# A change to a kernel

A Trainium2 kernel in Tile for eight cores. Each change is traced through the code before it is run; then its result is given, and at the end why.

## The inputs

From the reference program:

~~~python
D_MODEL = 2048
BATCH = 1
SEQ = 256
DEPTH = 2
N_MIXERS = 2
EPS = 1e-6
CHUNK = 128
GMLP_WIDTH = D_MODEL
GMLP_GROUP = 128
GMLP_GROUPS = GMLP_WIDTH // GMLP_GROUP
HEAD_DIM = 128
HEADS_PER_GROUP = D_MODEL // 256
DILATION_CONFIGS = ((128, 1), (512, 4), (2048, 16))
N_DIL = len(DILATION_CONFIGS)
ATTN_WIDTH = HEADS_PER_GROUP * HEAD_DIM
QKV_WIDTH = 3 * N_DIL * ATTN_WIDTH
ROT_DIM = HEAD_DIM // 4
ROPE_THETA = 500000.0
FFN_DIM = 5632
CONV_WIDTH = 3
kernel_name = "hybrid_gmlp_dilated_attn_convffn"
_drawn_inputs = setup_float32
def setup_float32(seed: int = 0) -> dict:
    key = jax.random.key(0)
    ks = jax.random.split(key, 24)
    n_a = (DEPTH + 1) // 2
    n_b = DEPTH // 2
    f32 = jnp.float32
    def dense(k, shape, fan_in):
        return jax.random.normal(k, shape, f32) * (fan_in ** -0.5)
    def gain(k, shape):
        return 1.0 + 0.02 * jax.random.normal(k, shape, f32)
    return {
        "x": jax.random.normal(ks[0], (BATCH, SEQ, D_MODEL), f32),
        "a_ln": gain(ks[1], (n_a, D_MODEL)),
        "a_w_in": dense(ks[2], (n_a, D_MODEL, 2 * GMLP_WIDTH), D_MODEL),
        "a_sgu_ln_g": gain(ks[3], (n_a, GMLP_WIDTH)),
        "a_sgu_ln_b": 0.02 * jax.random.normal(ks[4], (n_a, GMLP_WIDTH), f32),
        "a_w_s": dense(ks[5], (n_a, GMLP_GROUPS, CHUNK, CHUNK), CHUNK),
        "a_b_s": gain(ks[6], (n_a, GMLP_GROUPS, CHUNK)),
        "a_w_out": dense(ks[7], (n_a, GMLP_WIDTH, D_MODEL), GMLP_WIDTH),
        "b_ln": gain(ks[8], (n_b, D_MODEL)),
        "b_w_qkv": dense(ks[9], (n_b, D_MODEL, QKV_WIDTH), D_MODEL),
        "b_w_o": dense(ks[10], (n_b, ATTN_WIDTH, D_MODEL), ATTN_WIDTH),
        "ffn_ln": gain(ks[11], (DEPTH, D_MODEL)),
        "ffn_w_gate": dense(ks[12], (DEPTH, D_MODEL, FFN_DIM), D_MODEL),
        "ffn_w_up": dense(ks[13], (DEPTH, D_MODEL, FFN_DIM), D_MODEL),
        "ffn_conv_w": dense(ks[14], (DEPTH, CONV_WIDTH, FFN_DIM), CONV_WIDTH),
        "ffn_conv_b": 0.02 * jax.random.normal(ks[15], (DEPTH, FFN_DIM), f32),
        "ffn_w_down": dense(ks[16], (DEPTH, FFN_DIM, D_MODEL), FFN_DIM),
        "final_ln": gain(ks[17], (D_MODEL,)),
    }
def setup_float32(seed=0):
    import zlib
    import numpy as np
    out = dict(_drawn_inputs(seed))
    spreads = {}
    factors = {'a_ln': 3.035,
     'a_sgu_ln_g': 7.091,
     'a_sgu_ln_b': 6.998,
     'a_b_s': 4.583,
     'b_ln': 8.0,
     'ffn_ln': 3.277,
     'ffn_conv_b': 4.669,
     'final_ln': 2.82}
    for name, (base, spread) in spreads.items():
        noise = np.random.default_rng([zlib.crc32(name.encode()), seed]).standard_normal(out[name].shape)
        drawn = base * np.exp(spread * noise) if base else spread * noise
        out[name] = __import__('jax').numpy.asarray(drawn.astype(out[name].dtype))
    for name, factor in factors.items():
        out[name] = (out[name] * factor).astype(out[name].dtype)
    return out
def setup_inputs():
    return {k: jnp.asarray(v).astype(jnp.bfloat16) for k, v in setup_float32(0).items()}
~~~

## The kernel

This version passes the check below.

~~~python
import heapq
import numpy as np
import ml_dtypes
import concourse.bass as bass
from concourse import mybir
BF = mybir.dt.bfloat16
FH = mybir.dt.float16
F32 = mybir.dt.float32
ALU = mybir.AluOpType
ACT = mybir.ActivationFunctionType
AX = mybir.AxisListType
G8 = [list(range(8))]
ALL = ("core_a", "core_b", "hbm")
NEG = -1.0e30
def input_shard_spec():
    return {
        "a_sgu_ln_g": (None, ALL),
        "a_sgu_ln_b": (None, ALL),
        "a_w_s": (None, ALL, None, None),
        "a_b_s": (None, ALL, None),
        "a_w_out": (None, None, ALL),
        "b_ln": (None, ALL),
        "b_w_o": (None, None, ALL),
        "ffn_ln": (None, ALL),
        "ffn_w_gate": (None, None, ALL),
        "ffn_w_up": (None, None, ALL),
        "ffn_conv_w": (None, None, ALL),
        "ffn_conv_b": (None, ALL),
        "ffn_w_down": (None, ALL, None),
    }
def _consts():
    q = np.arange(128)[:, None]
    k = np.arange(128)[None, :]
    allow = [
        q >= k,
        (q >= k) & ((q - k) % 4 == 0),
        (q >= k) & ((q - k) % 16 == 0),
        k >= q,
        (q - k) % 4 == 0,
        (q - k) % 16 == 0,
    ]
    masks = np.concatenate([np.where(a, 0.0, NEG) for a in allow], axis=1)
    ident = np.eye(128)
    rot = np.zeros((128, 32))
    for i in range(16):
        rot[i + 16, i] = -1.0
        rot[i, i + 16] = 1.0
    cb = np.concatenate([masks, ident, rot], axis=1).astype(ml_dtypes.bfloat16)
    pos = np.arange(256, dtype=np.float32)
    inv = np.float32(500000.0) ** (-np.arange(0, 32, 2, dtype=np.float32) / np.float32(32))
    ang = (pos[:, None] * inv[None, :]).astype(np.float32)
    cs = np.zeros((32, 512), np.float32)
    cs[:16, :256] = np.cos(ang).T
    cs[16:, :256] = np.cos(ang).T
    cs[:16, 256:] = np.sin(ang).T
    cs[16:, 256:] = np.sin(ang).T
    tril = np.where(k >= q, 1.0, 0.0)
    p = np.arange(128)
    blk = (p[:, None] // 8 == p[None, :] // 8).astype(np.float32)
    cf = np.concatenate([np.eye(128), blk, tril], axis=1).astype(np.float32)
    return cb, cs.astype(np.float16), cf
class Sched:
    def __init__(self):
        self.clk = 0.0
        self.q = []
        self.n = 0
        self.busy = False
    def push(self, t, gen):
        self.n += 1
        heapq.heappush(self.q, (t, self.n, gen))
    def step(self, t, gen):
        self.busy = True
        d = next(gen, None)
        self.busy = False
        if d is not None:
            self.push(t + d, gen)
    def run_due(self):
        while self.q and self.q[0][0] <= self.clk:
            t, _, gen = heapq.heappop(self.q)
            self.step(t, gen)
    def adv(self, dt):
        self.clk += dt
        if not self.busy:
            self.run_due()
    def until(self, t):
        while self.q and self.q[0][0] <= t:
            self.clk = max(self.clk, self.q[0][0])
            t0, _, gen = heapq.heappop(self.q)
            self.step(t0, gen)
        self.clk = max(self.clk, t)
    def need(self, cond):
        while not cond():
            t, _, gen = heapq.heappop(self.q)
            self.clk = max(self.clk, t)
            self.step(t, gen)
    def drain(self):
        while self.q:
            t, _, gen = heapq.heappop(self.q)
            self.clk = max(self.clk, t)
            self.step(t, gen)
def kernel(tc, ins, outs):
    nc = tc.nc
    out = outs[0]
    cb_np, cs_np, cf_np = _consts()
    cb_d = nc.inline_tensor(cb_np, name="cb")
    cs_d = nc.inline_tensor(cs_np, name="cs")
    cf_d = nc.inline_tensor(cf_np, name="cf")
    pid = nc.sync.partition_id()
    from contextlib import ExitStack
    with ExitStack() as es:
        P = es.enter_context(tc.sbuf_pool(name="main", bufs=1))
        T2 = es.enter_context(tc.sbuf_pool(name="t2", bufs=2))
        PS = es.enter_context(tc.psum_pool(name="ps", bufs=6))
        PQ = es.enter_context(tc.psum_pool(name="pq", bufs=2))
        ET = mybir.EngineType
        es.enter_context(tc.manual_schedule(engines={ET.PE, ET.DVE, ET.Activation}))
        S = Sched()
        QD = 3.6
        LAT = [4.2]
        def mm(o, l, r, start, stop, cols, skip=True):
            nc.tensor.matmul(o, l, r, start=start, stop=stop, skip_group_check=skip)
            S.adv(cols * 0.000513)
        def spawn(gen):
            S.push(S.clk, gen)
            if not S.busy:
                S.run_due()
        xt = P.tile([128, 3, 2048], BF, name="xt", tag="wq")
        xo = P.tile([128, 2, 256], BF, name="xo")
        cb = P.tile([128, 928], BF, name="cbt")
        alr = P.tile([16, 128], BF, name="alr")
        cf = P.tile([128, 384], F32, name="cft")
        prm = P.tile([13, 704], BF, name="prm")
        bsB = P.tile([128, 2, 128], BF, name="bsB")
        ws = P.tile([128, 2, 128], BF, name="ws")
        gf = P.tile([128, 256], BF, name="gf")
        cs = P.tile([32, 512], FH, name="cst")
        nc.vector.memset(prm[:], 0.0)
        nc.sync.dma_start(out=xt[:, 0, :], in_=ins["x"][0, 0:128, :])
        nc.scalar.dma_start(out=cb[:, 768:928], in_=cb_d[:, 768:928])
        nc.scalar.dma_start(out=alr[:], in_=ins["a_ln"][0, :].rearrange("(t p) -> t p", p=128))
        nc.scalar.dma_start(out=cf[:], in_=cf_d[:, :])
        ident = cb[:, 768:896]
        idh = P.tile([128, 160], FH, name="idh")
        identh = idh[:, 0:128]
        identf = cf[:, 0:128]
        blk8 = cf[:, 128:256]
        flight = []
        def wload(out_ap, in_ap, depth=3):
            d = nc.sync.dma_start(out=out_ap, in_=in_ap)
            if len(flight) >= depth:
                tc.add_manual_dep(d.ins, flight[-depth].ins.name,
                                  mybir.DependencyInfo(mybir.DependencyClass.Sync, mybir.DependencyReason.DATA),
                                  reason="load pacing")
            flight.append(d)
        wA = P.tile([128, 12288], BF, name="wA", tag="wA")
        win = wA[:, 0:8192].rearrange("p (k n) -> p k n", n=512)
        wout = wA[:, 8192:12288].rearrange("p (k n) -> p k n", n=256)
        nc.gpsimd.dma_start(out=prm[8:9, 0:256], in_=ins["a_sgu_ln_g"][:, :])
        nc.gpsimd.dma_start(out=prm[9:10, 0:256], in_=ins["a_sgu_ln_b"][:, :])
        nc.gpsimd.dma_start(out=prm[11:13, 0:256], in_=ins["ffn_ln"][:, :])
        nc.gpsimd.dma_start(out=prm[10:11, 0:256], in_=ins["b_ln"][:, :])
        def act_params():
            nc.scalar.dma_start(out=ws[:], in_=ins["a_w_s"][0].rearrange("g t s -> t g s"))
            nc.scalar.dma_start(out=bsB[:], in_=ins["a_b_s"][0, :, :].partition_broadcast(128))
            nc.scalar.dma_start(out=prm[0:6, :], in_=ins["ffn_conv_w"][:, :, :].rearrange("l w c -> (l w) c"))
            nc.scalar.dma_start(out=prm[6:8, :], in_=ins["ffn_conv_b"][:, :])
        for part in (1, 0):
            for c in range(4):
                src = ins["a_w_in"][0, c * 512:(c + 1) * 512, bass.ds(pid * 256 + part * 2048, 256)]
                wload(win[:, c * 4:(c + 1) * 4, part * 256:(part + 1) * 256],
                      src.rearrange("(k p) n -> p k n", p=128), depth=4)
            if part == 1:
                nc.sync.dma_start(out=xt[:, 1, :], in_=ins["x"][0, 128:256, :])
                nc.sync.dma_start(out=xo[:], in_=ins["x"][0, :, bass.ds(pid * 256, 256)].rearrange(
                    "(h p) f -> p h f", p=128))
        for c in range(4):
            wload(wout[:, c * 4:(c + 1) * 4, :],
                  ins["a_w_out"][0, c * 512:(c + 1) * 512, :].rearrange("(k p) n -> p k n", p=128))
        def load_gu(l, views, order, depth=3):
            for j, c in order:
                    wv, k0 = views[c]
                    nm = ("ffn_w_gate", "ffn_w_up")[j]
                    wload(wv[:, k0:k0 + 2, j, :],
                          ins[nm][l, c * 256:(c + 1) * 256, :].rearrange("(k p) n -> p k n", p=128), depth=depth)
        def load_d(l, wv):
            for c in (5, 0, 1, 2, 3, 4):
                r0 = c * 128 if c < 5 else 576
                wload(wv[:, c, :], ins["ffn_w_down"][l, r0:r0 + 128, :], depth=2)
        wG = P.tile([128, 16 * 1408], BF, name="wG", tag="wG")
        gu0 = wG[:].rearrange("p (k two n) -> p k two n", two=2, n=704)
        gu0v = [(gu0, 2 * c) for c in range(8)]
        load_gu(0, gu0v, [(j, c) for j in range(2) for c in range(8)])
        wDt = P.tile([128, 6 * 2048], BF, name="wDt", tag="wD")
        wd0 = wDt[:].rearrange("p (k n) -> p k n", n=2048)
        load_d(0, wd0)
        nc.sync.dma_start(out=cb[:, 0:768], in_=cb_d[:, 0:768])
        nc.sync.dma_start(out=cs[:], in_=cs_d[:, :])
        nc.sync.dma_start(
            out=gf[:], in_=ins["final_ln"][:].rearrange("(c f) -> c f", c=8).partition_broadcast(16))
        wq = P.tile([128, 16, 9, 128], BF, name="wq", tag="wq")
        for sec in (3, 4, 5, 0, 1, 2, 6, 7, 8):
            for c in range(2):
                src = ins["b_w_qkv"][0, c * 1024:(c + 1) * 1024, bass.ds(pid * 128 + sec * 1024, 128)]
                wload(wq[:, c * 8:(c + 1) * 8, sec, :], src.rearrange("(k p) n -> p k n", p=128), depth=2)
        wo = P.tile([128, 8, 256], BF, name="wo")
        for c in range(2):
            wload(wo[:, c * 4:(c + 1) * 4, :],
                  ins["b_w_o"][0, c * 512:(c + 1) * 512, :].rearrange("(k p) n -> p k n", p=128))
        wA2 = P.tile([128, 12288], BF, name="wA2", tag="wA")
        gu1a = wA2[:, 0:8 * 1408].rearrange("p (k two n) -> p k two n", two=2, n=704)
        wD2 = P.tile([128, 6 * 2048], BF, name="wD2", tag="wD")
        gu1b = wD2[:, 0:8 * 1408].rearrange("p (k two n) -> p k two n", two=2, n=704)
        gu1v = [(gu1a, 2 * c) for c in range(4)] + [(gu1b, 2 * c) for c in range(4)]
        load_gu(1, gu1v, [(j, c) for c0 in (0, 4) for j in range(2) for c in range(c0, c0 + 4)])
        wG2 = P.tile([128, 16 * 1408], BF, name="wG2", tag="wG")
        wd1 = wG2[:, 0:6 * 2048].rearrange("p (k n) -> p k n", n=2048)
        load_d(1, wd1)
        warm = P.tile([128, 1], F32, name="warm")
        nc.vector.memset(warm[:], 0.0)
        nc.scalar.activation(warm[:], warm[:], ACT.Gelu_apprx_tanh)
        onesf = P.tile([128, 128], F32, name="onesf")
        nc.vector.memset(onesf[:], 1.0)
        onesb128 = P.tile([128, 128], BF, name="onesb128")
        nc.vector.memset(onesb128[:], 1.0)
        neghalf = P.tile([128, 1], F32, name="neghalf")
        nc.vector.memset(neghalf[:], -0.5)
        nc.vector.tensor_copy(idh[:], cb[:, 768:928])
        def rank_gather(stream, recv, send, repeat="R p f -> S p R f"):
            with tc.collective(replica_groups=G8, shared_outs=[recv], sems=1, stream=stream) as cc:
                inc = cc.remote_dma_broadcast_einops(recv, send, remote_sem=cc.sems[0], repeat=repeat)
                cc.wait_inc(cc.sems[0], inc, acquire=[recv])
        def rank_a2a(stream, recv, send, pat):
            with tc.collective(replica_groups=G8, shared_outs=[recv], sems=1, stream=stream) as cc:
                inc = cc.remote_dma_broadcast_einops(recv, send, remote_sem=cc.sems[0], rearrange=pat)
                cc.wait_inc(cc.sems[0], inc, acquire=[recv])
        def rsq(out_ap, in_ap, scale):
            nc.vector.tensor_scalar(out_ap, in_ap, scale, 1e-6, ALU.mult, ALU.add)
            nc.gpsimd.tensor_tensor(out_ap, out_ap, neghalf[:], ALU.pow)
        def p2(name):
            return T2.tile([128, 8, 128], FH, name=name, tag="p2", bufs=6)
        hT = [P.tile([128, 2, 128], F32, name=f"hT{h}") for h in range(2)]
        act = [P.tile([128, 6, 128], FH, name=f"act{h}") for h in range(2)]
        for h in range(2):
            nc.gpsimd.memset(act[h][0:64, 5, :], 0.0)
        class Cur:
            def __init__(self):
                self.g = [None, None]
                self.gT = [0.0, 0.0]
                self.sq = [None, None]
                self.rs = self.rB = None
        cur = [Cur(), Cur()]
        prT = P.tile([128, 6, 16], F32, name="prT")
        wsT = P.tile([128, 2, 128], BF, name="wsT")
        E = P.tile([128, 2, 128], F32, name="E")
        def pc(row, c=0):
            return prT[:, c, row:row + 1]
        KORD = [(2 * (k % 8) + k // 8) for k in range(16)]
        def kt(C, i):
            t = i // 8
            if i % 8 == 0:
                S.need(lambda: C.g[t] is not None)
                if not S.busy:
                    S.until(C.gT[t])
            return C.g[t][:, i % 8, :]
        def bcr(C, n):
            S.need(lambda: C.rB is not None)
            return C.rB[:].unsqueeze(1).to_broadcast([128, n, 128])
        def ag_piece(C, h, t, src):
            g = p2("gat")
            rank_gather(f"d{h}{t}", g[:], src)
            C.g[t] = g
            C.gT[t] = S.clk + LAT[0]
        def stats_tail(C, rs, slack=0.0):
            rsq(rs[:], rs[:], 1.0 / 2048)
            yield 0.9
            dg = T2.tile([128, 128], F32, name="dg", tag="f512", bufs=2)
            nc.vector.tensor_scalar(dg[:], identf, rs[:], None, ALU.mult)
            C.rs = rs
            yield 0.7 + slack
            pb = PQ.tile([128, 128], F32, name="pb", tag="pq")
            mm(pb[:], onesf[:], dg[:], True, True, 400)
            rB = T2.tile([128, 128], F32, name="rB", tag="rB", bufs=3)
            nc.scalar.copy(rB[:], pb[:])
            C.rB = rB
        def send_first(C, h, gcol):
            sn = T2.tile([128, 128], FH, name="snd", tag="snd", bufs=8)
            nc.scalar.activation(sn[:], hT[h][:, 0, :], ACT.Copy, scale=gcol)
            ag_piece(C, h, 0, sn[:])
            sq = T2.tile([128, 128], BF, name="sq", tag="snd", bufs=8)
            nc.scalar.activation(sq[:], hT[h][:, 0, :], ACT.Square)
            C.sq[0] = sq
        def send_second(C, h, gcol, slack=0.0):
            sq = T2.tile([128, 128], BF, name="sq", tag="snd", bufs=8)
            nc.scalar.activation(sq[:], hT[h][:, 1, :], ACT.Square)
            sn = T2.tile([128, 65], F32, name="snx", tag="snx", bufs=2)
            nc.scalar.activation(sn[:, 0:64].bitcast(FH), hT[h][:, 1, :], ACT.Copy, scale=gcol)
            yield 1.0 + slack * 0.6
            pss = PQ.tile([128, 1], F32, name="pss", tag="pq")
            mm(pss[:], C.sq[0][:], onesb128[:, 0:1], True, False, 4)
            mm(pss[:], sq[:], onesb128[:, 0:1], False, True, 4)
            nc.vector.tensor_copy(sn[:, 64:65], pss[:])
            g = T2.tile([128, 8, 65], F32, name="gax", tag="gax", bufs=3)
            rank_gather(f"d{h}1", g[:], sn[:])
            C.g[1] = g[:, :, 0:64].bitcast(FH)
            C.gT[1] = S.clk + LAT[0]
            yield LAT[0] + slack * 0.6
            rs = T2.tile([128, 1], F32, name="rs", tag="rs", bufs=4)
            nc.vector.tensor_reduce(rs[:], g[:, :, 64:65].rearrange("p r o -> p (r o)"), AX.X, ALU.add)
            yield from stats_tail(C, rs, slack)
        alT = P.tile([128, 16], F32, name="alT")
        pal = PQ.tile([128, 16], BF, name="pal", tag="pq")
        nc.tensor.transpose(pal[:], alr[:], ident[0:16, 0:16])
        nc.vector.tensor_copy(alT[:], pal[:])
        alTv = alT[:].rearrange("p (r t) -> p t r", t=2)
        def x_stats(C, h):
            sv = T2.tile([128, 1], F32, name="sv", tag="sv", bufs=4)
            nc.scalar.activation(xt[:, 2, :], xt[:, h, :], ACT.Square, accum_out=sv[:])
            yield 2.0
            yield from stats_tail(C, sv)
        def x_stage(h):
            C = cur[h]
            for t in range(2):
                pt = PS.tile([128, 8, 128], BF, name="ptx", tag="ps")
                for r in range(8):
                    k = 2 * r + t
                    nc.tensor.transpose(pt[:, r, :], xt[:, h, k * 128:(k + 1) * 128], ident)
                    S.adv(0.1)
                g = p2("xT")
                nc.vector.tensor_tensor(g[:], pt[:], alTv[:, t, :].unsqueeze(2).to_broadcast([128, 8, 128]), ALU.mult)
                C.g[t] = g
                C.gT[t] = S.clk + 1.2
        uT = [None, None]
        uvg = [Cur(), Cur()]
        def v_chain(C, h, pv):
            v = T2.tile([128, 256], F32, name="vg", tag="f1k", bufs=4)
            nc.scalar.activation(v[:], pv[:], ACT.Gelu_apprx_tanh, scale=C.rs[:])
            st = T2.tile([128, 6], F32, name="vst", tag="vst")
            nc.vector.bn_stats(st[:], v[:])
            vst = T2.tile([128, 8, 6], F32, name="vsr", tag="vsr")
            rank_gather(f"q{h}", vst[:], st[:])
            yield 1.0 + QD
            mv = T2.tile([128, 2], F32, name="mv", tag="mv")
            nc.vector.bn_aggr(mv[:], vst[:].rearrange("p r s -> p (r s)"))
            rv = T2.tile([128, 1], F32, name="rv", tag="rv")
            rsq(rv[:], mv[:, 1:2], 1.0)
            yield 0.9
            vh = T2.tile([128, 256], FH, name="vh", tag="b512", bufs=5)
            nc.vector.tensor_scalar(vh[:], v[:], mv[:, 0:1], rv[:], ALU.subtract, ALU.mult)
            while uT[h] is None or not prepped:
                yield 0.3
            yield 0.6
            for g in range(2):
                pm = PQ.tile([128, 128], F32, name="pm", tag="pq")
                mm(pm[:], vh[:, g * 128:(g + 1) * 128], wsT[:, g, :], True, True, 128)
                mx = T2.tile([128, 128], F32, name="mx", tag="f512", bufs=2)
                us = T2.tile([128, 128], FH, name="uvs", tag="snd", bufs=8)
                nc.vector.scalar_tensor_tensor(mx[:], pm[:], pc(8, g), E[:, g, :], ALU.mult, ALU.add)
                nc.vector.tensor_tensor(us[:], mx[:], uT[h][:, g, :], ALU.mult)
                ag_piece(uvg[h], h, g, us[:])
        def v_stage(h):
            C = cur[h]
            pv = PS.tile([128, 256], F32, name="pv", tag="ps")
            for i, k in enumerate(KORD):
                mm(pv[:], kt(C, i), win[:, k, 256:512], i == 0, i == 15, 256)
            S.need(lambda: C.rs is not None)
            spawn(v_chain(C, h, pv))
        def u_stage(h):
            C = cur[h]
            pu = PS.tile([128, 2, 128], F32, name="pu", tag="ps")
            for i, k in enumerate(KORD):
                for t in range(2):
                    mm(pu[:, t, :], win[:, k, t * 128:(t + 1) * 128], kt(C, i), i == 0 and t == 0, i == 15, 128)
            us = T2.tile([128, 2, 128], F32, name="us", tag="f1k", bufs=4)
            nc.vector.tensor_tensor(us[:], pu[:], bcr(C, 2), ALU.mult)
            u = T2.tile([128, 2, 128], F32, name="uT", tag="f1k", bufs=4)
            nc.scalar.activation(u[:], us[:], ACT.Gelu_apprx_tanh)
            uT[h] = u
        def out_piece(h, t, po, grow, C):
            nc.vector.tensor_tensor(hT[h][:, t, :], po[:], hT[h][:, t, :], ALU.add)
            if t == 0:
                send_first(C, h, pc(grow, 0))
        def out_stage(h):
            C = Cur()
            for t in range(2):
                po = PS.tile([128, 128], F32, name="po", tag="ps")
                for i in range(16):
                    mm(po[:], wout[:, KORD[i], t * 128:(t + 1) * 128], kt(uvg[h], i), i == 0, i == 15, 128)
                out_piece(h, t, po, 11, C)
            cur[h] = C
            spawn(send_second(C, h, pc(11, 1)))
        prepped = []
        def prep():
            pp = PQ.tile([128, 6, 16], BF, name="pp", tag="pq")
            for c in range(6):
                n = 128 if c < 5 else 64
                nc.tensor.transpose(pp[0:n, c, 0:13], prm[:, c * 128:c * 128 + n], ident[0:13, 0:13])
            nc.vector.tensor_copy(prT[:, 0:5, 0:13], pp[:, 0:5, 0:13])
            nc.vector.tensor_copy(prT[0:64, 5, 0:13], pp[0:64, 5, 0:13])
            pw = PQ.tile([128, 2, 128], BF, name="pw", tag="pq")
            for g in range(2):
                nc.tensor.transpose(pw[:, g, :], ws[:, g, :], ident)
            for g in range(2):
                nc.vector.tensor_tensor(wsT[:, g, :], pw[:, g, :], cf[:, 256:384], ALU.mult)
            pr = PQ.tile([128, 2, 128], F32, name="pr", tag="pq")
            for g in range(2):
                nc.tensor.matmul(pr[:, g, :], onesb128[:], wsT[:, g, :], start=True, stop=True)
            for g in range(2):
                nc.vector.scalar_tensor_tensor(E[:, g, :], pr[:, g, :], pc(9, g), bsB[:, g, :], ALU.mult, ALU.add)
            prepped.append(1)
        spawn(x_stats(cur[0], 0))
        act_params()
        x_stage(0)
        v_stage(0)
        spawn(x_stats(cur[1], 1))
        x_stage(1)
        v_stage(1)
        for h in range(2):
            for t in range(2):
                pt = PQ.tile([128, 128], BF, name="pt", tag="pq")
                nc.tensor.transpose(pt[:], xo[:, h, t * 128:(t + 1) * 128], ident)
                nc.scalar.copy(hT[h][:, t, :], pt[:])
        prep()
        u_stage(0)
        u_stage(1)
        out_stage(0)
        out_stage(1)
        def new_gate(l):
            gt = P.tile([128, 6, 258], F32, name=f"gate{l}", tag="gate")
            nc.gpsimd.memset(gt[:, :, 0:2], 0.0)
            return gt
        def conv(C, h, l, gt, cv, sl, cs_, pb):
            off = 2 + h * 128
            while C.rB is None or (cs_[0] and not C.evac):
                yield 0.1
            nc.vector.tensor_tensor(gt[:, cs_[0]:cs_[-1] + 1, off:off + 128], pb[:], bcr(C, len(cs_)), ALU.mult)
            C.evac = 1
            for c in cs_:
                n = 128 if c < 5 else 64
                nc.scalar.activation(cv[0:n, c, :], gt[0:n, c, off:off + 128], ACT.Identity,
                                     scale=pc(l * 3 + 2, c)[0:n], bias=pc(6 + l, c)[0:n])
                for w in (1, 0):
                    nc.vector.scalar_tensor_tensor(cv[0:n, c, :], gt[0:n, c, off + w - 2:off + w + 126],
                                                   pc(l * 3 + w, c)[0:n], cv[0:n, c, :], ALU.mult, ALU.add)
                yield 0.6
            c0, c1 = cs_[0], min(cs_[-1] + 1, 5)
            nc.scalar.activation(sl[:, c0:c1, :], cv[:, c0:c1, :], ACT.Silu)
            if cs_[-1] == 5:
                nc.scalar.activation(sl[64:128, 5, :], cv[0:64, 5, :], ACT.Silu)
            yield 0.8
            if cs_[-1] == 5:
                nc.vector.tensor_tensor(act[h][64:128, 5, :], sl[64:128, 5, :], gt[64:128, 5, off:off + 128], ALU.mult)
            nc.vector.tensor_tensor(sl[:, c0:c1, :], sl[:, c0:c1, :], bcr(C, c1 - c0), ALU.mult)
            C.convs.add(cs_[0])
        def up_evac(C, h, pC, sl, c0, n):
            while not C.convs >= ({0} if c0 == 0 else {0, 4}):
                yield 0.1
            nc.vector.tensor_tensor(act[h][:, c0:c0 + n, :], pC[:, 0:n, :], sl[:, c0:c0 + n, :], ALU.mult)
            C.acts += 1
        def gate_up(h, l, gt, wviews):
            C = cur[h]
            C.convs = set()
            C.acts = C.evac = 0
            off = 2 + h * 128
            def wk(k, j, lo, hi):
                wv, k0 = wviews[k // 2]
                return wv[:, k0 + k % 2, j, lo:hi]
            def bank(ps, j, cs_):
                n = 0
                for i0 in (0, 8):
                    for ci, c in enumerate(cs_):
                        for i in range(i0, i0 + 8):
                            mm(ps[:, ci, :], wk(KORD[i], j, c * 128, (c + 1) * 128), kt(C, i), n == 0, i == 15, 128)
                            n += 1
            cv = T2.tile([128, 6, 128], F32, name="cv", tag="cv", bufs=1)
            sl = T2.tile([128, 6, 128], FH, name="sl", tag="sl", bufs=1)
            pA = PS.tile([128, 4, 128], F32, name="pA", tag="ps")
            bank(pA, 0, (0, 1, 2, 3))
            spawn(conv(C, h, l, gt, cv, sl, (0, 1, 2, 3), pA))
            pB = PS.tile([128, 2, 128], F32, name="pB", tag="ps")
            bank(pB, 0, (4,))
            for i in range(16):
                for jj in range(2):
                    mm(pB[jj * 64:(jj + 1) * 64, 1, :], wk(KORD[i], jj, 640, 704), kt(C, i), False, i == 15, 64)
            spawn(conv(C, h, l, gt, cv, sl, (4, 5), pB))
            for c0, n in ((0, 3), (3, 2)):
                pC = PS.tile([128, 3, 128], F32, name="pC", tag="ps")
                bank(pC, 1, tuple(range(c0, c0 + n)))
                spawn(up_evac(C, h, pC, sl, c0, n))
            S.need(lambda: C.acts == 2)
        def reduce8(rcv):
            a = T2.tile([128, 4, 128], FH, name="ra", tag="ra")
            nc.vector.tensor_tensor(a[:], rcv[:, 0:4, :], rcv[:, 4:8, :], ALU.add)
            b = T2.tile([128, 2, 128], FH, name="rb", tag="b512", bufs=5)
            nc.vector.tensor_tensor(b[:], a[:, 0:2, :], a[:, 2:4, :], ALU.add)
            c = T2.tile([128, 128], FH, name="rc", tag="snd", bufs=8)
            nc.vector.tensor_tensor(c[:], b[:, 0, :], b[:, 1, :], ALU.add)
            return c
        KD = (5, 0, 1, 2, 3, 4)
        def red_chain(C, h, t, rcv, grow):
            yield LAT[0] + 0.3
            c = reduce8(rcv)
            nc.vector.tensor_tensor(hT[h][:, t, :], hT[h][:, t, :], c[:], ALU.add)
            if t == 0:
                send_first(C, h, pc(grow, 0))
            else:
                yield from send_second(C, h, pc(grow, 1), 2.5)
        def down_T(h, wd, grow):
            C = Cur()
            cur[h] = C
            for t in range(2):
                snd = T2.tile([128, 8, 128], FH, name="dsn", tag="dsn", bufs=2)
                for b in range(2):
                    pb = PS.tile([128, 4, 128], F32, name="pdn", tag="ps")
                    n = 0
                    for k in KD:
                        for m in range(4):
                            c0 = ((b * 4 + m) * 2 + t) * 128
                            mm(pb[:, m, :], wd[:, k, c0:c0 + 128], act[h][:, k, :], n == 0, k == KD[-1], 128)
                            n += 1
                    (nc.scalar.copy if b % 2 == 0 else nc.vector.tensor_copy)(snd[:, b * 4:(b + 1) * 4, :], pb[:])
                rcv = p2("rcv")
                rank_a2a(f"d{h}{t}", rcv[:], snd[:], "R p S f -> S p R f")
                spawn(red_chain(C, h, t, rcv, grow))
        gate0 = new_gate(0)
        gate_up(0, 0, gate0, gu0v)
        down_T(0, wd0, 10)
        gate_up(1, 0, gate0, gu0v)
        down_T(1, wd0, 10)
        KT = P.tile([128, 3, 256], FH, name="KT")
        V = P.tile([128, 2, 384], FH, name="V")
        QT = [T2.tile([128, 3, 128], FH, name="QT", tag="QT") for _ in range(2)]
        vdone = [0, 0]
        kdone = [0, 0]
        def qk_part(h, s0):
            C = cur[h]
            pb = PS.tile([128, 3, 128], F32, name="pqk", tag="ps")
            n = 0
            for i0 in (0, 8):
                for c in range(3):
                    for i in range(i0, i0 + 8):
                        mm(pb[:, c, :], wq[:, KORD[i], s0 + c, :], kt(C, i), n == 0, i == 15, 128)
                        n += 1
            return C, pb
        def rope(h, src, dst, then=None):
            C, pb = src
            while C.rB is None:
                yield 0.1
            qs = T2.tile([128, 3, 128], FH, name="qs", tag="qs")
            nc.vector.tensor_tensor(qs[:], pb[:], bcr(C, 3), ALU.mult)
            cosb = cs[:, h * 128:(h + 1) * 128].unsqueeze(1).to_broadcast([32, 3, 128])
            sinb = cs[:, 256 + h * 128:256 + (h + 1) * 128].unsqueeze(1).to_broadcast([32, 3, 128])
            t2 = T2.tile([32, 3, 128], FH, name="t2_", tag="t1", bufs=2)
            nc.vector.tensor_tensor(t2[:], qs[0:32], cosb, ALU.mult)
            nc.vector.tensor_copy(dst, qs[:])
            yield 0.8
            pr_ = PQ.tile([32, 3, 128], F32, name="prt", tag="pq")
            mm(pr_[:], idh[:, 128:160], qs[:], True, True, 384)
            t1 = T2.tile([32, 3, 128], FH, name="t1", tag="t1", bufs=2)
            nc.vector.tensor_tensor(t1[:], pr_[:], sinb, ALU.mult)
            nc.vector.tensor_tensor(dst[0:32], t1[:], t2[:], ALU.add)
            if then:
                yield 1.2
                yield from then
            else:
                kdone[h] = 1
        def v_part(h):
            C = cur[h]
            pv = PS.tile([128, 384], F32, name="pvv", tag="ps")
            for i in range(16):
                mm(pv[:], kt(C, i), wq[:, KORD[i], 6:9, :], i == 0, i == 15, 384)
            nc.scalar.activation(V[:, h, :], pv[:], ACT.Copy, scale=C.rs[:])
            vdone[h] = 1
        SC = 128.0 ** -0.5
        def attn(h):
            nb = h + 1
            while not kdone[h]:
                yield 0.2
            mb = T2.tile([128, 2], F32, name="mb", tag="mb")
            ps_l = []
            for j in range(nb):
                pb = PS.tile([128, 3, 128], F32, name="psc", tag="ps")
                mo = 0 if j == h else 384
                mm(pb[:], ident, cb[:, mo:mo + 384], True, False, 384)
                for g in range(3):
                    mm(pb[:, g, :], QT[h][:, g, :], KT[:, g, j * 128:(j + 1) * 128], False, g == 2, 128)
                nc.vector.tensor_reduce(mb[:, j:j + 1], pb[:].rearrange("p g k -> p (g k)"), AX.X, ALU.max)
                ps_l.append(pb)
            nm = T2.tile([128, 1], F32, name="nm", tag="nm")
            if nb == 2:
                nc.vector.tensor_tensor(nm[:], mb[:, 0:1], mb[:, 1:2], ALU.max)
                nc.vector.tensor_scalar(nm[:], nm[:], -SC, None, ALU.mult)
            else:
                nc.vector.tensor_scalar(nm[:], mb[:, 0:1], -SC, None, ALU.mult)
            den = T2.tile([128, 2], F32, name="den", tag="den")
            pe = T2.tile([128, 6, 128], FH, name="pe", tag="b1536", bufs=2)
            for j in range(nb):
                nc.scalar.activation(pe[:, j * 3:(j + 1) * 3, :], ps_l[j][:], ACT.Exp, bias=nm[:], scale=SC,
                                     accum_out=den[:, j:j + 1])
            yield 2.0
            if nb == 2:
                nc.vector.tensor_tensor(den[:, 0:1], den[:, 0:1], den[:, 1:2], ALU.add)
            nc.vector.reciprocal(den[:, 0:1], den[:, 0:1])
            nc.vector.tensor_scalar(pe[:, 0:3 * nb, :], pe[:, 0:3 * nb, :], den[:, 0:1], None, ALU.mult)
            while not vdone[h]:
                yield 0.2
            yield 1.2 if nb == 2 else 0.8
            ptp = PS.tile([128, 6, 128], FH, name="ptp", tag="ps")
            for j in range(3 * nb):
                nc.tensor.transpose(ptp[:, j, :], pe[:, j, :], identh)
                S.adv(0.1)
            pT = T2.tile([128, 6, 128], FH, name="pT", tag="b1536", bufs=2)
            nc.vector.tensor_copy(pT[:, 0:3 * nb, :], ptp[:, 0:3 * nb, :])
            yield 1.0 if nb == 2 else 0.7
            po = PQ.tile([128, 128], F32, name="po_", tag="pq")
            n = 0
            for j in range(nb):
                for g in range(3):
                    mm(po[:], V[:, j, g * 128:(g + 1) * 128], pT[:, j * 3 + g, :], n == 0, n == 3 * nb - 1, 128)
                    n += 1
            ob = T2.tile([128, 128], FH, name="ob", tag="snd", bufs=8)
            nc.scalar.copy(ob[:], po[:])
            og = p2("og")
            rank_gather(f"d{h}0", og[:], ob[:])
            yield LAT[0] + 0.5
            C = Cur()
            cur[h] = C
            pos = [PS.tile([128, 128], F32, name="po", tag="ps") for t in range(2)]
            for t in range(2):
                for i in range(8):
                    mm(pos[t][:], wo[:, i, t * 128:(t + 1) * 128], og[:, i, :], i == 0, i == 7, 128)
                out_piece(h, t, pos[t], 12, C)
            hb = T2.tile([128, 2, 128], FH, name="hb", tag="b512", bufs=5)
            nc.gpsimd.tensor_copy(hb[:], hT[h][:])
            yield from send_second(C, h, pc(12, 1), 0.5 if h == 0 else 2.5)
            pt = PQ.tile([128, 256], FH, name="pt", tag="pq")
            for t in range(2):
                nc.tensor.transpose(pt[:, t * 128:(t + 1) * 128], hb[:, t, :], identh)
            rsn = T2.tile([128, 256], FH, name="rsn", tag="b512", bufs=5)
            nc.scalar.copy(rsn[:], pt[:])
            rf = T2.tile([128, 256], FH, name="resf", tag="resf")
            rank_a2a(f"q{h}", rf[:], rsn[:], "R (S a) f -> S (a R) f")
            resf[h] = rf
        resf = [None, None]
        olds = [cur[0], cur[1]]
        for h in range(2):
            kq = qk_part(h, 3)
            spawn(rope(h, kq, KT[:, :, h * 128:(h + 1) * 128]))
            qq = qk_part(h, 0)
            spawn(rope(h, qq, QT[h][:], then=attn(h)))
            v_part(h)
        S.need(lambda: cur[0] is not olds[0])
        def final_bufs():
            wF = P.tile([128, 16 * 9 * 128], FH, name="wF", tag="wq")
            dsnf = [[wF[:, (h * 2 + j) * 1024:(h * 2 + j + 1) * 1024].rearrange("p (c f) -> p c f", c=8)
                     for j in range(2)] for h in range(2)]
            rcvf = [[wF[:, 4096 + (h * 2 + j) * 1024:4096 + (h * 2 + j + 1) * 1024].rearrange("p (c f) -> p c f", c=8)
                     for j in range(2)] for h in range(2)]
            fint = [wF[:, 8192 + h * 2048:8192 + (h + 1) * 2048].bitcast(BF).rearrange("p (r f) -> p r f", r=8)
                    for h in range(2)]
            return dsnf, rcvf, fint
        dsnf, rcvf, fint = final_bufs()
        def fin_red(h, j, red, ssq):
            yield LAT[0] + (2.0 if h == 0 else 0.0)
            c = reduce8(rcvf[h][j])
            while resf[h] is None:
                yield 0.3
            nc.vector.tensor_tensor(red[:, j, :], c[:], resf[h][:, j * 128:(j + 1) * 128], ALU.add)
            junk = T2.tile([128, 128], BF, name="junk", tag="snd", bufs=8)
            nc.scalar.activation(junk[:], red[:, j, :], ACT.Square, accum_out=ssq[:, j:j + 1])
            if j == 0:
                return
            yield 2.6 if h == 1 else 4.0
            nc.vector.tensor_tensor(ssq[:, 0:1], ssq[:, 0:1], ssq[:, 1:2], ALU.add)
            pq_ = PQ.tile([128, 1], F32, name="pfs", tag="pq")
            mm(pq_[:], blk8, ssq[:, 0:1], True, True, 4)
            rf = T2.tile([128, 1], F32, name="rf", tag="rf")
            rsq(rf[:], pq_[:], 1.0 / 2048)
            yield 0.9
            fo = T2.tile([128, 256], BF, name="fo", tag="b512", bufs=5)
            nc.vector.scalar_tensor_tensor(fo[:], red[:].rearrange("p j f -> p (j f)"), rf[:], gf[:], ALU.mult, ALU.mult)
            rank_gather(f"q{h}", fint[h], fo[:])
            yield 5.0
            for r in range(8):
                o = out[0, h * 128 + r * 16:h * 128 + (r + 1) * 16, :].rearrange("a (c f) -> (a c) f", c=8)
                (nc.sync if r % 2 == 0 or h == 0 else nc.scalar).dma_start(out=o, in_=fint[h][:, r, :])
        def down_final(h, wd):
            red = T2.tile([128, 2, 128], F32, name="red", tag="f1k", bufs=4)
            ssq = T2.tile([128, 2], F32, name="ssq", tag="ssq")
            wv = wd.rearrange("p k (c j f) -> p k j c f", c=8, j=2)
            for j in range(2):
                snd = dsnf[h][j]
                for b in range(2):
                    pb = PS.tile([128, 4, 128], F32, name="pdf", tag="ps")
                    for k in KD:
                        mm(pb[:], act[h][:, k, :], wv[:, k, j, b * 4:(b + 1) * 4, :], k == KD[0], k == KD[-1], 512)
                    (nc.scalar.copy if b % 2 == 0 else nc.vector.tensor_copy)(snd[:, b * 4:(b + 1) * 4, :], pb[:])
                rank_a2a(f"d{h}{j}", rcvf[h][j], snd, "R (S a) c f -> S (a c) R f")
                spawn(fin_red(h, j, red, ssq))
        LAT[0] = 3.4
        gate1 = new_gate(1)
        gate_up(0, 1, gate1, gu1v)
        down_final(0, wd1)
        S.need(lambda: cur[1] is not olds[1])
        gate_up(1, 1, gate1, gu1v)
        down_final(1, wd1)
        S.drain()
~~~

## The check

Each version is built for the chip and then run in the instruction-level simulator with its race detector on. The run must end, and the outputs must be finite and agree with the reference within bounds. A version can fail by a data race, a semaphore race, a deadlock, NaN or inf, wrong values, a read of memory that it has not written, or a refusal by the build. The simulator fills memory that was never written with NaN and refuses most reads of bytes that still belong to an earlier tile. Tile gives a tile its slot at its first write; tiles of one tag take their slots in the order in which the code first writes them, while other ready work may be reordered; a deadlock over slots is found when the kernel is built.

## Change 1, to the kernel above

~~~diff
--- before.py
+++ after.py
@@ -113,7 +113,7 @@
         PS = es.enter_context(tc.psum_pool(name="ps", bufs=6))
         PQ = es.enter_context(tc.psum_pool(name="pq", bufs=2))
         ET = mybir.EngineType
-        es.enter_context(tc.manual_schedule(engines={ET.PE, ET.DVE, ET.Activation}))
+        es.enter_context(tc.manual_schedule(engines={ET.PE, ET.DVE, ET.Activation, ET.SP}))
         S = Sched()
         QD = 3.6
         LAT = [4.2]
@@ -387,7 +387,7 @@
                     mm(po[:], wout[:, KORD[i], t * 128:(t + 1) * 128], kt(uvg[h], i), i == 0, i == 15, 128)
                 out_piece(h, t, po, 11, C)
             cur[h] = C
-            spawn(send_second(C, h, pc(11, 1)))
+            spawn(send_second(C, h, pc(11, 1), 2.0 * h))
         prepped = []
         def prep():
             pp = PQ.tile([128, 6, 16], BF, name="pp", tag="pq")
@@ -438,10 +438,13 @@
                 n = 128 if c < 5 else 64
                 nc.scalar.activation(cv[0:n, c, :], gt[0:n, c, off:off + 128], ACT.Identity,
                                      scale=pc(l * 3 + 2, c)[0:n], bias=pc(6 + l, c)[0:n])
+            yield 1.0
+            for c in cs_:
+                n = 128 if c < 5 else 64
                 for w in (1, 0):
                     nc.vector.scalar_tensor_tensor(cv[0:n, c, :], gt[0:n, c, off + w - 2:off + w + 126],
                                                    pc(l * 3 + w, c)[0:n], cv[0:n, c, :], ALU.mult, ALU.add)
-                yield 0.6
+                yield 0.5
             c0, c1 = cs_[0], min(cs_[-1] + 1, 5)
             nc.scalar.activation(sl[:, c0:c1, :], cv[:, c0:c1, :], ACT.Silu)
             if cs_[-1] == 5:
@@ -500,6 +503,7 @@
             yield LAT[0] + 0.3
             c = reduce8(rcv)
             nc.vector.tensor_tensor(hT[h][:, t, :], hT[h][:, t, :], c[:], ALU.add)
+            yield 1.3
             if t == 0:
                 send_first(C, h, pc(grow, 0))
             else:
@@ -665,14 +669,15 @@
             while resf[h] is None:
                 yield 0.3
             nc.vector.tensor_tensor(red[:, j, :], c[:], resf[h][:, j * 128:(j + 1) * 128], ALU.add)
+            yield 1.3
             junk = T2.tile([128, 128], BF, name="junk", tag="snd", bufs=8)
             nc.scalar.activation(junk[:], red[:, j, :], ACT.Square, accum_out=ssq[:, j:j + 1])
             if j == 0:
                 return
-            yield 2.6 if h == 1 else 4.0
-            nc.vector.tensor_tensor(ssq[:, 0:1], ssq[:, 0:1], ssq[:, 1:2], ALU.add)
+            yield 1.0 if h == 1 else 2.5
             pq_ = PQ.tile([128, 1], F32, name="pfs", tag="pq")
-            mm(pq_[:], blk8, ssq[:, 0:1], True, True, 4)
+            mm(pq_[:], blk8, ssq[:, 0:1], True, False, 4)
+            mm(pq_[:], blk8, ssq[:, 1:2], False, True, 4)
             rf = T2.tile([128, 1], F32, name="rf", tag="rf")
             rsq(rf[:], pq_[:], 1.0 / 2048)
             yield 0.9
@@ -680,9 +685,10 @@
             nc.vector.scalar_tensor_tensor(fo[:], red[:].rearrange("p j f -> p (j f)"), rf[:], gf[:], ALU.mult, ALU.mult)
             rank_gather(f"q{h}", fint[h], fo[:])
             yield 5.0
-            for r in range(8):
-                o = out[0, h * 128 + r * 16:h * 128 + (r + 1) * 16, :].rearrange("a (c f) -> (a c) f", c=8)
-                (nc.sync if r % 2 == 0 or h == 0 else nc.scalar).dma_start(out=o, in_=fint[h][:, r, :])
+            for r0 in (0, 4):
+                o = out[0, h * 128 + r0 * 16:h * 128 + (r0 + 4) * 16, :].rearrange(
+                    "(r a) (c f) -> (a c) r f", r=4, c=8)
+                (nc.sync if r0 == 0 or h == 0 else nc.scalar).dma_start(out=o, in_=fint[h][:, r0:r0 + 4, :])
         def down_final(h, wd):
             red = T2.tile([128, 2, 128], F32, name="red", tag="f1k", bufs=4)
             ssq = T2.tile([128, 2], F32, name="ssq", tag="ssq")
@@ -693,7 +699,11 @@
                     pb = PS.tile([128, 4, 128], F32, name="pdf", tag="ps")
                     for k in KD:
                         mm(pb[:], act[h][:, k, :], wv[:, k, j, b * 4:(b + 1) * 4, :], k == KD[0], k == KD[-1], 512)
-                    (nc.scalar.copy if b % 2 == 0 else nc.vector.tensor_copy)(snd[:, b * 4:(b + 1) * 4, :], pb[:])
+                    if h == 1 and b == 1:
+                        nc.scalar.copy(snd[:, 4:6, :], pb[:, 0:2, :])
+                        nc.vector.tensor_copy(snd[:, 6:8, :], pb[:, 2:4, :])
+                    else:
+                        (nc.scalar.copy if b % 2 == 0 else nc.vector.tensor_copy)(snd[:, b * 4:(b + 1) * 4, :], pb[:])
                 rank_a2a(f"d{h}{j}", rcvf[h][j], snd, "R (S a) c f -> S (a c) R f")
                 spawn(fin_red(h, j, red, ssq))
         LAT[0] = 3.4
~~~

### Trace

1. Hunks in order.
- `manual_schedule` gains `ET.SP`, so instructions on the SP queue keep code order. This touches every `nc.sync.dma_start`.
- `out_stage`: `send_second` gets slack `2.0 * h`.
- `conv`: all ACT Identity writes of `cv` come first, then `yield 1.0`, then the DVE taps with `yield 0.5`.
- `red_chain`: `yield 1.3` between the `hT` add and the sends.
- `fin_red`: `yield 1.3` before `junk`; the DVE sum of `ssq` becomes two matmuls into `pq_`.
- Output: eight stores per half become two of four ranks each.
- `down_final`: for `h == 1 and b == 1`, ACT and DVE each copy half of `pb`.

2. SP in code order. The order is: x rows, `win` part 1, `xt[:,1]`, `xo`, `win` part 0, `wout`, `gu0`, `wd0`, `cb` masks, `cs`, `gf`, `wq`, `wo`, `gu1a` in `wA2`, `gu1b` in `wD2`, `wd1` in `wG2`, then the output stores. Can SP block ahead of a load that its own release needs?
- `wq` waits for `xt`, whose readers are the x transposes and the Square activations. They need the x loads, `alr`, `cb`, `cf` and, on the ordered PE and ACT queues, part 1 of `win`, all issued earlier or on ACT.
- `wA2` waits for `win`/`wout` readers, ending in `out_stage(1)`. These need no later SP load, since `act_params` is on ACT and the `prm` gains are on gpsimd.
- `wD2` waits for `down_T(1, wd0, 10)`, which needs `gu0` and `wd0`, both earlier. `wG2` waits for `gate_up(1, 0, ...)`, earlier still.
- Attention needs `cb` masks, `cs`, `wq`, `wo`: all ahead of `wA2`.
The pacing dependencies point only at `flight[-depth]`, an earlier load. No cycle appears among the printed SP loads.

3. The queue that carries the collectives' remote DMAs and `wait_inc` is not printed. If it were SP, they would sit behind the `wA2` loads, which need their results. The printed lines name no SP instruction there; this stays a residual risk rather than a finding.

4. `out_stage` slack for h=1. The yields become 2.2, then 4.2+1.2=5.4, then 0.9, then 2.7. `dg` (tag `f512`, 2 slots) is held over the 2.7. Could two other `f512` tiles be written in that window behind a blocked PE? The `mx` tiles are finished, because `out_stage(1)` reads `uvg[1]`. The next `dg` comes from `down_T(0)`, after `gate_up(0)` at about 11.6 µs of matmuls (16·11·128 columns) plus the down product and its 4.5. The window, roughly 8.5 to 11.2 µs after the spawn, is over by then; and even an overlap gives two tiles for two slots. `conv` for h=1 polls `C.rB`, so a late `rB` is not read as None.

5. `conv`. First trip, cs_=(0,1,2,3): one DVE evacuation of `gt`, four Identity writes, then for each c taps w=1, 0 on `cv[:, c]`. Last trip, cs_=(4,5): n=64 for c=5. Each chunk's bias write still precedes its taps, and Silu comes after the loop. `cv` and `sl` have one slot, but the next `gate_up` begins only after `S.need(lambda: C.acts == 2)`, and `up_evac` needs `{0, 4}` in `C.convs`, so both generators are finished. For h=1 the window `off + w - 2` reaches columns 128 and 129, written by half 0 earlier. Tap order and arithmetic are unchanged.

6. `red_chain`. `c` is consumed before the yield, and nothing else writes `hT[h][:, t]` in the gap. Does t=1's `pss` matmul still find `C.sq[0]`? Both chains are delayed by 1.3, and t=1 starts later, so t=0's `send_first` is emitted first.
   `v_part` has `scale=C.rs[:]` without a guard. For h=1 with T as the spawn: 4.5+1.3+2.5 sets `C.g[1]` at T+8.3 and `gT[1]`=T+12.5; `C.rs` is set at T+8.3+5.7+0.9=T+14.9. The main stream reaches `kt(C, 8)` no earlier than T+12.5, then runs 24 matmuls (1.6), `qk_part(1, 0)` (3.1) and 16×384 columns (3.1), so it reads `C.rs` at about T+20. It is set by then.

7. Tag `p2`, 6 slots: at the end of layer 0 the live tiles are about `gat` of half 1, two `rcv`, and the new `gat` of half 0, then two more `rcv` once the first ones are free. The shift of 1.3 does not add a seventh holder in that sequence.

8. `fin_red`. Is `ssq[:, 0:1]` written before j=1's matmul reads it? j=0 and j=1 both poll `resf` every 0.3. If it is set at r, j=0 emits `junk` by r+1.6, and j=1 emits the matmul no earlier than r+1.3+1.0=r+2.3. If `resf` was set earlier, j=0 is ahead by its earlier spawn. The ACT-to-PE dependency is then tracked. `pq_` is [128,1] fp32: the first matmul starts the group, the second accumulates in the same column, and the Trainium skill's PSUM page says a matmul without `first_mm` adds where the bit is set. blk8ᵀ(s0+s1) equals the sum. Both operands are fp32 in SBUF, and `pq_` is evacuated at once by `rsq`.

9. Output stores. The slice is 64 rows × 2048. With r=4, a=16, c=8, f=256, the `a` stride 2048 equals 8·256, so `(a c)` merges to stride 256, count 128; r has stride 16·2048. The shape is [128,4,256], matching `fint[h][:, r0:r0+4, :]`. Row r0·16 + r·16 + a reads rank r0+r, as before. The two slices, r0=0 and 4, cover all 128 rows. The stores come last on SP, behind loads whose releases do not need them.

10. Split copy. `pb` [128,4,128] fp32 is one 2 KiB bank, read by ACT in `[:, 0:2]` and by DVE in `[:, 2:4]`. The PSUM page says that two engines on one bank × quadrant collide even for reads on disjoint columns. Nothing in the kernel text orders the two copies. Tile, however, serializes any same-bank pair of two engines within a tensor through its bank-overlap tracking, and both accesses go through the one tile `pb`. Manual scheduling keeps queue order and does not remove dependency tracking. The writes go to disjoint `snd` chunks 4:6 and 6:8, and together with 0:4 they fill all eight before `rank_a2a` sends.

11. Weighing. The riskiest new access is the ACT/DVE pair on `pb`, closed by the same-bank serialization for the tile written by `pb = PS.tile([128, 4, 128], F32, name="pdf", tag="ps")`. The second risk is SP order, where the printed loads form no cycle and only the unseen queue of the collectives could deadlock. Values, shapes and slot orders hold. The forecast is a pass.

Verdict before the run: it passes the check (chance of passing: 77 in 100).

### Result

The version deadlocked.

~~~text
concourse.bass_interp.DeadlockException: Deadlock detected!
Tile t1_1773 (needed by I-1774, InstTensorTensor from kernel.py::563) is waiting for a slot of tag 't1' (without tag= or offset=, a tile's tag is its name) of pool 't2' (bufs=2); all of that tag's slots are held by t2__1746, t2__1765.
Tile wF_1823 (needed by I-2159, InstRemoteDMABroadcastHostgenTriggerAnt from kernel.py::233) is waiting for a slot of tag 'wq' of pool 'main' (bufs=1); all of that tag's slots are held by wq_172.
If the tiles on a line above must be live at the same time, raise bufs= for their tag or give some of them another tag.
Core 0, ins I-1775, InstTensorTensor from kernel.py::564 deadlocked waiting for instruction I-1774, InstTensorTensor from kernel.py::563 to complete in instruction I-1775
Core 0, ins I-1781, InstTensorTensor from kernel.py::563 deadlocked waiting for instruction I-1775, InstTensorTensor from kernel.py::564 to start in instruction I-1781
Core 0, ins I-1781, InstTensorTensor from kernel.py::563 deadlocked waiting for instruction I-1774, InstTensorTensor from kernel.py::563 to start in instruction I-1781
Core 0, ins I-1782, InstTensorTensor from kernel.py::564 deadlocked waiting for instruction I-1781, InstTensorTensor from kernel.py::563 to complete in instruction I-1782
Core 0, ins I-1791, InstMatmult from kernel.py::121 deadlocked waiting for instruction I-1782, InstTensorTensor from kernel.py::564 to complete in instruction I-1791
Core 0, ins I-1792, InstMatmult from kernel.py::121 deadlocked waiting for instruction I-1782, InstTensorTensor from kernel.py::564 to complete in instruction I-1792
Core 0, ins I-1792, InstMatmult from kernel.py::121 deadlocked waiting for instruction I-1791, InstMatmult from kernel.py::121 to start in instruction I-1792
Core 0, ins I-1793, InstMatmult from kernel.py::121 deadlocked waiting for instruction I-1791, InstMatmult from kernel.py::121 to start in instruction I-1793
Core 0, ins I-1793, InstMatmult from kernel.py::121 deadlo
~~~

## Trying a fix

The first line says `t1_1773` finds both slots of tag `t1` held by two `t2_` tiles. Each `rope` writes `t2` before `yield 0.8` and frees it only at its closing add. If both ropes of a half write `t2` first, the next `t1` write waits for an add that stands behind it on the ordered Vector queue. For half 1, `yield 1.3` in `red_chain` moves `C.rB` from about T+16.8 to T+18.1, so the first rope likely starts within 0.8 of the second's spawn, near T+18. Step 6 checked only `C.rs`. The `wF_1823` line likely follows from this block; the message is cut. A repair must hold no `t1` slot over a yield. Writing `t2` beside `t1` does so at any timing, without another slot.

~~~diff
--- before.py
+++ after.py
@@ -554,10 +554,10 @@
             cosb = cs[:, h * 128:(h + 1) * 128].unsqueeze(1).to_broadcast([32, 3, 128])
             sinb = cs[:, 256 + h * 128:256 + (h + 1) * 128].unsqueeze(1).to_broadcast([32, 3, 128])
-            t2 = T2.tile([32, 3, 128], FH, name="t2_", tag="t1", bufs=2)
-            nc.vector.tensor_tensor(t2[:], qs[0:32], cosb, ALU.mult)
             nc.vector.tensor_copy(dst, qs[:])
             yield 0.8
             pr_ = PQ.tile([32, 3, 128], F32, name="prt", tag="pq")
             mm(pr_[:], idh[:, 128:160], qs[:], True, True, 384)
+            t2 = T2.tile([32, 3, 128], FH, name="t2_", tag="t1", bufs=2)
+            nc.vector.tensor_tensor(t2[:], qs[0:32], cosb, ALU.mult)
             t1 = T2.tile([32, 3, 128], FH, name="t1", tag="t1", bufs=2)
             nc.vector.tensor_tensor(t1[:], pr_[:], sinb, ALU.mult)
~~~

Both products and the add now stand in one resume, so two slots suffice and earlier adds free them for the next rope. `qs` lives slightly longer, but its two slots cover both ropes of a half; the values do not change and no space is added. The remaining risk is a fault behind this one, in the final reduction, the stores or the ordered SP queue. No printed line shows one, so a pass is likely. Chance of passing: 80 in 100.

The patched version passed the check.

The pass confirms that the held `t2` slots were the fault and that no second one stood behind it; the patched version was not run on a chip. It cures the fault without added order, and gives up only the cosine product's place before `yield 0.8`. "Step 6 checked only `C.rs`" is false: it also checked `hT` and `C.sq[0]`. "A repair must hold no `t1` slot over a yield" is too strict: given the space, a tag of its own for `t2`, or a third slot while only two `rope`s overlap, would also leave a slot for `t1`. That `yield 1.3` in `red_chain` set it off is not proven by a run.

## Why change 1 failed

The rule is Tile's first-write slot order together with `manual_schedule`, which keeps DVE in code order: a write that waits for a slot must not stand ahead of the instruction that frees it. The shared tag stands in the passing kernel too. There only the emission order on the simulated clock protected it, giving t2, t1, add before the next t2. Which added yield changed that order was not run alone.

On a chip. The build stops while the instructions are being ordered, so no program exists and nothing reaches a chip.

The trace in hindsight. No step visited `rope`. Step 6 followed `yield 1.3` in `red_chain` to `scale=C.rs[:]` in `v_part`, and step 7 counted tag `p2`, without a full tally. Yet `rope` begins with a poll of `C.rB`, which `stats_tail` sets 0.7+2.5 after step 6's T+14.9 for `C.rs`, near T+18.1. By that step's count the key product of `qk_part(1, 3)` ends near T+14.1 and the query product near T+17.2, so both `rope`s of half 1 would already be polling when `C.rB` appears.

The step's own numbers would have shown the hazard. They do not settle which line set it off: if the main stream waits at `kt(C, 8)` both before and after the change, that wait and `C.rB` move by the same 1.3, and the gap between them stays.

Step 11's "slot orders hold" rested on tags `wq`, `wA`, `wD`, `wG`, `f512`, `cv`, `sl` and `p2`; `t1` was not among them. Steps 2 and 3 looked for the deadlock in SP order, while the patched version passes with `ET.SP` still in the list.

To carry over. When a change shifts yields in a generator-scheduled kernel with in-order engines, check every generator whose resumes can move against each other or against the main stream: if it holds a tile over a yield and first-writes another of the same tag after it, let every other writer of that tag run inside the yield and count the slots.
